# A change to a kernel

A Trainium2 kernel in raw Bass. Each change is traced through the code before it is run; then its result is given, and at the end why.

## The inputs

From the reference program:

~~~python
D_MODEL = 1024
BATCH = 1
SEQ = 1024
DEPTH = 1
DEC_BATCH = 8
DEC_SEQ = 1
PAST_LEN = 8192
PAGE_SIZE = 128
POOL_WIDTH = D_MODEL // 2
POOL_WINDOWS = (2, 4, 8, 16)
N_POOL_GROUPS = len(POOL_WINDOWS)
POOL_GROUP_DIM = POOL_WIDTH // N_POOL_GROUPS
POOL_STATE_LEN = max(POOL_WINDOWS) - 1
N_HEADS = 8
QK_NOPE_DIM = 64
QK_ROPE_DIM = 32
QK_HEAD_DIM = QK_NOPE_DIM + QK_ROPE_DIM
V_HEAD_DIM = 64
MLA_WIDTH = N_HEADS * V_HEAD_DIM
Q_LORA_RANK = 384
KV_LORA_RANK = 256
MIX_WIDTH = POOL_WIDTH + MLA_WIDTH
IN_WIDTH = POOL_WIDTH + Q_LORA_RANK + KV_LORA_RANK + QK_ROPE_DIM
D_FF = 2816
CONV_WIDTH = 3
CONV_STATE_LEN = CONV_WIDTH - 1
ROPE_BASE = 10000.0
RMS_EPS = 1e-6
Q_BLOCK = 128
kernel_name = "hymba_pool_mla_convffn_step"
~~~

The reference program's inputs, by name, type and shape:

~~~text
x_prompt: float32 [1, 1024, 1024]
x_sample: float32 [8, 1, 1024]
cache_ckv: float32 [1, 640, 128, 256]
cache_kpe: float32 [1, 640, 128, 32]
state_pool: float32 [1, 8, 15, 512]
state_conv: float32 [1, 8, 2, 2816]
page_table: int32 [8, 64]
g_mix: float32 [1, 1024]
w_in: float32 [1, 1024, 1184]
g_q_a: float32 [1, 384]
w_uq: float32 [1, 384, 768]
g_qn: float32 [1, 80]
g_kv_a: float32 [1, 256]
w_uk: float32 [1, 256, 8, 64]
g_kn: float32 [1, 80]
w_uv: float32 [1, 256, 8, 64]
w_pool: float32 [1, 4, 128, 128]
s_pool: float32 [1, 512]
g_out: float32 [1, 1024]
w_o: float32 [1, 1024, 1024]
g_ffn: float32 [1, 1024]
w_gate: float32 [1, 1024, 2816]
w_up: float32 [1, 1024, 2816]
conv_w: float32 [1, 3, 2816]
conv_b: float32 [1, 2816]
w_down: float32 [1, 2816, 1024]
~~~

## The kernel

This version passes the check below. Parts that the changes do not touch are left out, as marked.

~~~python
from contextlib import ExitStack
import math
import numpy as np
import concourse.bass as bass
from concourse import mybir
F32 = mybir.dt.float32
F32R = mybir.dt.float32r
I32 = mybir.dt.int32
ALU = mybir.AluOpType
ACT = mybir.ActivationFunctionType
AX = mybir.AxisListType
P = 128
# ... lines 13 to 15 left out
NB = 8
PAST = 8192
# ... lines 18 to 24 left out
NH, DN, DR, DV = 8, 64, 32, 64
DH = DN + DR
# ... lines 27 to 82 left out
def inputs_and_heads(nc, io, keep):
# ... lines 84 to 87 left out
    with ExitStack() as stack:
# ... lines 89 to 124 left out
        keep.counts = c.at("counts", [P, 4, 16], F32, free_raw + 4480)
# ... lines 126 to 148 left out
        keep.projected, keep.u_out, keep.kpe_out, keep.state_kept = projected, u_out, kpe_out, state_kept
        keep.u_kept, keep.q_kept, keep.kv_kept, keep.w_kv_in = u_kept, q_kept, kv_kept, w_kv_in
        keep.q_turned, keep.kv_turned, keep.stored_kv = q_turned, kv_turned, stored_kv
        keep.roped, keep.w_lo_done, keep.pages_in = roped, w_lo_done, pages_in
# ... lines 153 to 212 left out
        def _(act):
# ... lines 214 to 222 left out
            def hi(n):
                for half in range(2):
# ... lines 225 to 227 left out
                    nc.scalar.activation(hT_hi[:, n % 2, 4 * half:4 * half + 4, :],
                                         tr[:, half, :].rearrange("p (c t) -> p c t", t=P),
                                         ACT.Copy).then_inc(hi_done, 1)
            def latents(n):
# ... lines 232 to 242 left out
                nc.scalar.activation(u_nat[:, b, :], out[:, b, 0, 0:PW], ACT.Copy).then_inc(u_out, 1)
# ... lines 244 to 246 left out
            def kept_u(n):
                i, bu = ORDER[n], POST[n][0]
                act.wait_ge(u_turned, n + 1)
                if i < PT:
                    nc.scalar.activation(keep.uT[:, :, HIST + i * P:HIST + (i + 1) * P],
                                         tr[:, bu, :].rearrange("p (g t) -> p g t", t=P), ACT.Copy).then_inc(u_kept, 1)
                else:
                    nc.scalar.activation(keep.usT[:, :, :, HIST],
                                         tr[:, bu, :].rearrange("p (g t) -> p g t", t=P)[:, :, 0:NB],
                                         ACT.Copy).then_inc(u_kept, 1)
            def kept_latents(n):
# ... lines 258 to 260 left out
                nc.scalar.activation(keep.cqT[:, :, cols], tr[:, bq, 0:RQ].rearrange("p (g t) -> p g t", t=P),
                                     ACT.Copy).then_inc(q_kept, 1)
                act.wait_ge(kv_turned, n + 1)
                nc.scalar.activation(keep.ckvT[:, :, cols], tr[:, bk, 0:RK].rearrange("p (g t) -> p g t", t=P),
                                     ACT.Copy).then_inc(kv_kept, 1)
            def keep_state():
                act.wait_ge(state_turned, 1)
                nc.scalar.activation(keep.usT[:, :, :, 0:HIST],
                                     tr[:, 1, :].rearrange("p (g n) -> p g n", n=P)[:, :, 0:NB * HIST]
                                     .rearrange("p g (b r) -> p g b r", r=HIST), ACT.Copy).then_inc(state_kept, 1)
# ... lines 271 to 275 left out
            for k in range(DC):
                act.wait_ge(w_in[k % WB], 16 * (k // WB + 1))
                nc.scalar.activation(w_hi[:, k, :], w_raw[k % WB], ACT.Copy, scale=g_mix[:, k:k + 1]).then_inc(w_hi_done, 1)
# ... lines 279 to 511 left out
class Heads:
    HALF = 512
    def __init__(self, nc, io, keep, c, tr, out):
        self.nc, self.io, self.keep, self.T, self.out = nc, io, keep, tr, out
# ... lines 516 to 535 left out
        self.sq_k = place("sq_k", [P, NH * DN])
# ... lines 537 to 549 left out
        self.u_hi = [c.at(f"{n}_hi", [P, RK // P, NH * DN], F32R, half + 8 * D * i) for i, n in enumerate(("uk", "uv"))]
        self.u_lo = [c.at(f"{n}_lo", [P, RK // P, NH * DN], F32R, half + 8 * D * i + 4 * D) for i, n in enumerate(("uk", "uv"))]
# ... lines 552 to 566 left out
        keep.mask_in = c.sem("mask_in")
# ... lines 568 to 580 left out
    def sync(self, sp):
        nc, io, keep, consts = self.nc, self.io, self.keep, self.consts
        col = lambda ap, a, n: ap[0, a:a + n].rearrange("(p o) -> p o", o=1)
        sp.wait_ge(keep.projected, NT)
        with nc.allow_non_contiguous_dma(reason="gains as columns, a few hundred values"):
            for j, name in enumerate(("g_qn", "g_kn")):
                sp.dma_start(self.g_col[0:DN + HR, j:j + 1], col(io[name], 0, DN + HR)).then_inc(consts, 16)
                sp.dma_start(self.g_col[DN + HR:DH, j:j + 1], col(io[name], DN, HR)).then_inc(consts, 16)
            sp.dma_start(self.s_pool[:], io["s_pool"][0].rearrange("(g p) -> p g", p=P)).then_inc(consts, 16)
        sp.dma_start(self.w_pool[:], io["w_pool"][0].rearrange("g c d -> c g d")).then_inc(consts, 16)
        for j, name in enumerate(("g_qn", "g_kn")):
            sp.dma_start(self.g_row[:, j, 0:DN + HR], row_broadcast(io[name], DN + HR)).then_inc(consts, 16)
        sp.dma_start(keep.causal[:], io["causal"]).then_inc(keep.mask_in, 16)
    def project(self, pe, i, between=None):
        nc, keep, w_uk, w_uq = self.nc, self.keep, self.keep.w_uk, self.w_uq
# ... lines 596 to 638 left out
        nc, keep, T, number, units = self.nc, self.keep, self.T, self.number, self.units
# ... lines 640 to 690 left out
    def weights_hi(self, act, keep_last_u):
        nc, keep, G = self.nc, self.keep, 4 * DH
        act.wait_ge(keep.w_kv_in, 32)
        act.wait_ge(keep.projected, NT)
        nc.scalar.activation(self.u_hi[0][:], self.u_raw[0][:], ACT.Copy).then_inc(self.w_halved, 1)
# ... lines 696 to 698 left out
        for k in range(RQ // P):
            for g in range(2):
                nc.scalar.activation(self.uq_hi[2 * k + g], self.w_uq[:, k, g * G:(g + 1) * G], ACT.Copy)\
                  .then_inc(self.w_halved, 1)
    def latents_hi(self, act, i):
# ... lines 704 to 708 left out
        self.nc.scalar.activation(self.lat_hi[i % 2][:], self.lat[:, :, i * P:(i + 1) * P], ACT.Copy)\
          .then_inc(self.lat_hi_done, 1)
    def scalar(self, act, keep_last_u, keep_last_latents):
        nc, keep, T, number = self.nc, self.keep, self.T, self.number
        sq_q, sq_k, sq_e, kpe_ss, s_pool = self.sq_q, self.sq_k, self.sq_e, self.kpe_ss, self.s_pool
        step = Steps(act, self.act_step)
# ... lines 715 to 732 left out
        def keep_units(i, us):
            for u in us:
# ... lines 735 to 740 left out
                if u == 0:
                    nc.scalar.activation(keep.v[:, i, :], t[:, :], ACT.Copy).then_inc(self.unit_out, 1)
                elif u < 3:
                    nc.scalar.activation(keep.kT[:, hs, cols], heads, ACT.Copy).then_inc(self.unit_out, 1)
                else:
                    if i == 0 and u == 3:
                        act.wait_ge(self.gains, 1)
                    nc.scalar.activation(keep.qT[:, hs, cols], heads, ACT.Copy,
# ... lines 749 to 751 left out
        nc.scalar.activation(self.u_hi[1][:], self.u_raw[1][:], ACT.Copy).then_inc(self.w_halved, 1)
# ... lines 753 to 768 left out
        def keep_pooled(g, j):
            n = number["y", g, j]
            act.wait_ge(self.units, n + 1)
            nc.scalar.activation(keep.mixT[:, g, j * self.HALF:(j + 1) * self.HALF], T[:, n % 2, 0:self.HALF], ACT.Copy,
# ... lines 773 to 778 left out
        for g in range(4):
            last = nc.scalar.activation(keep.mixT[:, g, SEQ:TOK], T[:, n % 2, g * NB:(g + 1) * NB], ACT.Copy,
# ... lines 781 to 800 left out
    def vector(self, dve):
        nc, keep = self.nc, self.keep
# ... lines 803 to 805 left out
        step = Steps(dve, self.dve_step)
        def constants():
# ... lines 808 to 812 left out
            step(nc.vector.tensor_copy(g_row[:, :, DN + HR:DH], g_row[:, :, DN:DN + HR]))
# ... lines 814 to 819 left out
        def sums(i):
            dve.wait_ge(self.squared, i + 1)
            step(nc.vector.tensor_reduce(ss[:, 0, :], sq_q[:].rearrange("p (h d) -> p h d", d=DH), AX.X, ALU.add))
            step(nc.vector.tensor_reduce(ss[:, 1, :], sq_k[:].rearrange("p (h d) -> p h d", d=DN), AX.X, ALU.add))
# ... lines 824 to 826 left out
        def scale_heads(i):
# ... lines 828 to 839 left out
            rq = rs[:, 0:NH].unsqueeze(2).to_broadcast([P, NH, DH])
            rk = rs[:, NH:2 * NH].unsqueeze(2)
# ... lines 842 to 846 left out
            nc.vector.tensor_tensor(k_nat[:, b, :, 0:DN], K.rearrange("p (h d) -> p h d", d=DN),
                                    rk.to_broadcast([P, NH, DN]), ALU.mult)
            nc.vector.tensor_tensor(k_nat[:, b, :, DN:DH], keep.kpe[:, i:i + 1, :].to_broadcast([P, NH, DR]),
                                    rk.to_broadcast([P, NH, DR]), ALU.mult).then_inc(self.k_ready, 1)
# ... lines 851 to 877 left out
        step(nc.vector.tensor_tensor(keep.q_s[:], q_nat[0:NB, b], g_row[0:NB, 0:1, :].to_broadcast([NB, NH, DH]),
# ... lines 879 to 881 left out
    def gpsimd(self, pool):
        nc, keep, q_nat, rot = self.nc, self.keep, self.q_nat, self.rot
        step = Steps(pool, self.pool_step)
        def rotate(i):
            pool.wait_ge(self.q_scaled, i + 1)
            a, b_ = q_nat[:, i % 2, :, DN:DN + HR], q_nat[:, i % 2, :, DN + HR:DH]
            cos = keep.cos[:, i:i + 1, :].to_broadcast([P, NH, HR])
            sin = keep.sin[:, i:i + 1, :].to_broadcast([P, NH, HR])
# ... lines 890 to 899 left out
def attend_prompt(nc, io, keep):
    with ExitStack() as stack:
# ... lines 902 to 908 left out
        S = c.ps("S", [P, 2, SEQ])
        T = c.ps("T", [P, 2, 512])
        O = c.ps("O", [P, 2, 512])
        scored, masked, maxed, exped, normed = (c.sem(n) for n in ("scored", "masked", "maxed", "exped", "normed"))
# ... lines 913 to 922 left out
        w_ukT = [c.at(f"w_ukT{n}", [DN, NH, P], F32, keep.dead + 4 * D + 8 * D * n) for n in range(2)]
        mirrorT = c.at("mirrorT", [DN, NH, NB], F32, keep.dead + 40 * D)
# ... lines 925 to 947 left out
        def _(pool):
# ... lines 949 to 954 left out
            pool.dma_start(keep.q_dram.rearrange("b (h d) -> b h d", h=NH), keep.q_s[:, :, DN:DH]).then_inc(q_stored, 16)
            step(nc.gpsimd.memset(keep.s_new[:], MASKED))
            step(nc.gpsimd.tensor_scalar(off, keep.own[:], 1.0, -MASKED, ALU.subtract, ALU.mult))
            step(nc.gpsimd.tensor_tensor(mine, keep.own[:], keep.s_own[:].unsqueeze(1).to_broadcast([NB, NB, NH]),
# ... lines 959 to 975 left out
            nc.gpsimd.tensor_tensor(keep.w_row, keep.v_row, stat[BETA].unsqueeze(2).to_broadcast([NB, NH, DN]), ALU.mult)\
# ... lines 977 to 981 left out
            pool.dma_start(keep.w_mirror, row_broadcast(keep.w_dram[0:1, :], NH * DN)).then_inc(row_in, 16)
            pool.dma_start(keep.coef[:].rearrange("p b h -> p (b h)"), row_broadcast(keep.coef_dram, NB * NH))\
# ... lines 984 to 986 left out
            for ck in range(2):
                nc.gpsimd.tensor_tensor(keep.fresh[:, 0, ck, :].rearrange("p (h d) -> p h d", h=NH),
                                        keep.w_mirror.rearrange("p (h d) -> p h d", h=NH),
                                        keep.u[:, ck, 0, :].unsqueeze(2).to_broadcast([P, NH, DN]), ALU.mult)\
# ... lines 991 to 1001 left out
        def _(pe):
            def score(n):
# ... lines 1004 to 1011 left out
                last.then_inc(scored, 1)
            def prepare(u):
# ... lines 1014 to 1016 left out
                if what == "w":
                    for j in range(4):
                        h, ck = divmod(4 * k + j, 2)
                        last = nc.tensor.transpose(t[0:DN, j * P:(j + 1) * P], keep.w_uk[:, ck, h * DN:(h + 1) * DN],
                                                   keep.ident[:])
                elif what == "q":
                    pe.wait_ge(arm_made, 1)
                    for h in range(NH):
                        last = nc.tensor.transpose(t[0:DN, h * NB:(h + 1) * NB], keep.v_row[:, h, :],
# ... lines 1026 to 1068 left out
        def _(dve):
            step = Steps(dve, reflect_step)
            def reflect():
                q = keep.q_s[:, :, 0:DN]
# ... lines 1073 to 1077 left out
                step(nc.vector.tensor_tensor(keep.v_row, q, ge.unsqueeze(2).to_broadcast([NB, NH, DN]), ALU.mult))
# ... lines 1079 to 1082 left out
            def peak(n):
                _, i, _ = items[n]
                dve.wait_ge(scored, n + 1)
# ... lines 1086 to 1113 left out
        def _(act):
# ... lines 1115 to 1122 left out
            def keep_p(n):
                if n % 2 == 0 and n >= 4:
                    act.wait_ge(mixed, n // 2 - 1)
                for u in range(first_unit[n], end_unit[n]):
                    act.wait_ge(turned, u + 1)
                    dst, src = keep_unit(u)
                    nc.scalar.activation(dst, src, ACT.Copy).then_inc(kept, 1)
            def keep_out(s):
                hp, i, _ = items[2 * s]
                act.wait_ge(mixed, s + 1)
                nc.scalar.activation(keep.mixT[:, 4 + hp, i * P:(i + 1) * P], O[:, s % 2, 0:P], ACT.Copy)\
# ... lines 1134 to 1144 left out
            def keep_prepared(u):
# ... lines 1146 to 1148 left out
                if what == "w":
                    for ck in range(2):
                        last = nc.scalar.activation(w_ukT[ck][:, 2 * k:2 * k + 2, :],
                                                    t[0:DN].rearrange("p (a c k) -> p a c k", a=2, c=2)[:, :, ck, :], ACT.Copy)
                elif what == "q":
                    last = nc.scalar.activation(mirrorT[:].rearrange("p h b -> p (h b)"), t[0:DN, 0:NH * NB], ACT.Copy)
                else:
                    last = nc.scalar.activation(keep.u[:], t[:, 0:2 * NH * NB].rearrange("p (c h b) -> p c b h", c=2, h=NH),
                                                ACT.Copy)
                last.then_inc(kept, 1)
            def split_w(ck):
                act.wait_ge(w_made, ck + 1)
                nc.scalar.activation(keep.w_hi[:, 0, ck, :], keep.fresh[:, 0, ck, :], ACT.Copy).then_inc(w_hi_set, 1)
# ... lines 1162 to 1180 left out
TILES = PAST // P
PAIRS = TILES // 2
WIDE = NH * DN
RING = CHUNKS * 3 // 2
RAWS = (TILES + 1) * NH
CELLS = RAWS + 2 * TILES * NH + TILES
# ... lines 1187 to 1196 left out
    par = b % 2
# ... lines 1198 to 1207 left out
def cache_and_merge(nc, io, keep):
    START, PACE = 36, 7
    with ExitStack() as stack:
# ... lines 1211 to 1217 left out
        probs = c.at("probs", [P, TILES + 1, NH], F32, near + 32 * D)
        assert near + 32 * D + 4 * (TILES + 1) * NH <= wide
# ... lines 1220 to 1242 left out
        cut = [0, RAWS, RAWS + TILES * NH, RAWS + 2 * TILES * NH, CELLS]
        raw, rot, ss = (cells[:, :, cut[n]:cut[n + 1]].rearrange("p a (t h) -> p a t h", h=NH) for n in range(3))
# ... lines 1245 to 1250 left out
        head_rows = after("head_rows", [P, TILES, NH])
# ... lines 1252 to 1274 left out
        KS = banks[:, 0:4, :].rearrange("p (t a) n -> p t a n", a=2)
        KK, SQ = KS[:, :, 0, :], KS[:, :, 1, :]
# ... lines 1277 to 1287 left out
        keyed, squared, summed, scored = c.sem("keyed"), c.sem("squared"), c.sem("summed"), c.sem("scored")
# ... lines 1289 to 1322 left out
        keep.half_done, keep.h_lo_done, keep.x1_half, keep.x1_stored = half_done, h_lo_done, x1_half, stored
        keep.tiles_stored = [16 * len(range(n, NT, XS)) for n in range(XS)]
# ... lines 1325 to 1328 left out
        def _(sp):
# ... lines 1330 to 1357 left out
            sp.wait_ge(summed, NB * TILES)
# ... lines 1359 to 1370 left out
                if i + 3 < PT:
                    sp.wait_ge(half_done, 2 * i + 2)
                    load_m(i + 3)
                sp.wait_ge(x1_half, 2 * i + 2)
                sp.dma_start(keep.x_dram[i, 0:width(i), :], x[i % XS][0:width(i), :]).then_inc(stored[i % XS], 16)
                if i + XS < NT:
                    sp.wait_ge(normed, i + 1)
                    sp.wait_ge(stored[i % XS], 16 * (i // XS + 1))
                    if i + XS < PT:
                        load_x(i + XS)
                    else:
                        sp.dma_start(x[PT % XS][0:NB, :], io["x_sample"].rearrange("b s d -> (b s) d")).then_inc(x_in[PT % XS], 16)
                if i == HEADS_AT:
                    sp.wait_ge(head_out, 1)
                    mlp.load(sp, 0, 0)
                if i == TURN_AT:
                    mlp.load(sp, 1, 0)
            mlp.sync(sp)
            down.sync(sp)
            for n in range(XS):
                sp.wait_ge(stored[n], keep.tiles_stored[n])
        PARTS = ((0, TILES * 3 // 4), (TILES * 3 // 4, TILES))
        def sequences(eng, body, last=None):
            for b in range(NB):
                body(b % 2, b, b // 2)
        @block.gpsimd
        def _(pool):
            def chunk_sums(i):
                n = width(i)
                pool.wait_ge(mix_squared, i + 1)
                step(nc.gpsimd.tensor_tensor(msq[:, :, 0:2, 0:n], msq[:, :, 0:2, 0:n], msq[:, :, 2:4, 0:n], ALU.add))
                nc.gpsimd.tensor_tensor(msq[:, :, 0, 0:n], msq[:, :, 0, 0:n], msq[:, :, 1, 0:n], ALU.add)\
                  .then_inc(chunks_added, 1)
            step = Steps(pool, pool_step)
            def product(b, u):
                par, k, made = b % 2, 2 * (u % 4), b * PAIRS + u
                if u == 0:
                    pool.wait_ge(q_in[par], 16 * (b // 2 + 1))
                if u % 4 == 0:
                    pool.wait_ge(slot_in[par * CHUNKS + u // 4], 32 * (b // 2 + 1))
                if made >= 2:
                    pool.wait_ge(product_read, made - 1)
                keys = kpe[:, (b * CHUNKS + u // 4) % RING, k * DR:(k + 2) * DR].rearrange("p (k d) -> p k d", d=DR)
                nc.gpsimd.tensor_tensor(products[u % 2][:].rearrange("p (k h) d -> p k h d", h=NH),
                                        keys.unsqueeze(2).to_broadcast([P, 2, NH, DR]),
                                        q_row[par].rearrange("p (h d) -> p h d", d=DR).unsqueeze(1)
                                        .to_broadcast([P, 2, NH, DR]), ALU.mult).then_inc(product_made, 1)
            def tail_mean(b, a=0, z=TILES):
                mean = ss[:, b % 2, a:z]
                if b >= 1 and a == 0:
                    pool.wait_ge(shifted, b)
                pool.wait_ge(summed, b * TILES + z)
                pool.wait_ge(pe_summed, b * CHUNKS + z // 8)
                step(nc.gpsimd.tensor_tensor(mean, mean, kss[:, b % 2, a:z].unsqueeze(2)
                                             .to_broadcast([P, z - a, NH]), ALU.add))
# ... lines 1426 to 1431 stand in the diff
                pool.wait_ge(averaged, b + 1 + part)
                pool.wait_ge(guessed, b + 1 + part)
                step(newton_rsqrt(nc.gpsimd, step, guess[:, a:z], ss[:, b % 2, a:z], guess[:, a:z], tmp[:, a:z]))
            def tail_scale(b, a=0, z=TILES):
                step(nc.gpsimd.tensor_tensor(raw[:, b % 2, a:z], raw[:, b % 2, a:z], guess[:, a:z], ALU.mult))
            def tail_own(b):
                nc.gpsimd.tensor_copy(raw[:, b % 2, TILES, :], keep.s_new[:, b, :]).then_inc(complete, 1)
            def tail_shift(b):
                pool.wait_ge(reduced, b + 1)
                nc.gpsimd.tensor_tensor(raw[:, b % 2], raw[:, b % 2], top_all[:].unsqueeze(1)
                                        .to_broadcast([P, TILES + 1, NH]), ALU.subtract).then_inc(shifted, 1)
            def paced(b, n):
                pool.wait_ge(summed, (b - 1) * TILES + START + PACE * n // 2)
                gather(nc, io, keep, b, (n,))
            def sequence(par, b, r):
                for n in range(PAIRS):
                    if b == 0 and n % 4 == 0 and 4 <= n < 4 * (CHUNKS - 2):
                        pool.wait_ge(summed, 2 * n)
                        gather(nc, io, keep, 0, (n // 4 + 2,))
                    product(b, n)
                    if b >= 1:
                        if n == MEAN_AT:
                            tail_mean(b - 1)
                        if n == RAW_AT:
                            tail_raw(b - 1)
                        if n == NORM_AT:
                            tail_norm(b - 1)
                        if n == OWN_AT:
                            tail_scale(b - 1)
                            tail_own(b - 1)
                        if n == SHIFT_AT:
                            tail_shift(b - 1)
                    if b + 1 < NB and n in GATHER_AT:
                        if GATHER_AT[n][0] == 0:
                            if b == 0:
                                pool.wait_ge(keep.mixed_stored, 16 * (1 + NH // 2))
                            else:
                                pool.wait_ge(weighted, b)
                        for k in GATHER_AT[n]:
                            paced(b + 1, k)
                    if b == NB - 1 and n == 26:
                        tail_mean(b, *PARTS[0])
                        tail_raw(b, *PARTS[0])
                    if b == NB - 1 and n == 29:
                        tail_norm(b, 0, *PARTS[0])
                        tail_scale(b, *PARTS[0])
            gather(nc, io, keep, 0, (1, 2))
            sequences(pool, sequence)
            chunk_sums(0)
            b = NB - 1
            tail_mean(b, *PARTS[1])
            tail_raw(b, *PARTS[1])
            tail_norm(b, 1, *PARTS[1])
            tail_scale(b, *PARTS[1])
            tail_own(b)
# ... lines 1487 to 1492 left out
        def _(pe):
# ... lines 1494 to 1510 left out
                    pe.wait_ge(reduced, b)
                nc.tensor.transpose(topT, top[:], keep.ident[:]).then_inc(top_turned, 1)
            def spread_top(b):
                pe.wait_ge(diag_set, b + 1)
                nc.tensor.matmul(spread, keep.ones[0:NH, :], diag[:], start=True, stop=True).then_inc(top_spread, 1)
            def keys(par, b, n):
                pe.wait_ge(lo_done, b * PAIRS + n + 1)
                for t in range(2):
                    if n >= 1 or b > 0:
                        pe.wait_ge(scored, b * TILES + 2 * n + t - 1)
                    terms = [(x, w, ck) for ck in range(2) for x, w in ((hi, w_hi), (hi, w_lo), (lo, w_hi))]
                    for m, (x, w, ck) in enumerate(terms):
                        last = nc.tensor.matmul(KK[:, t, :], x[:, n % 2, t, ck, :], w[:, par, ck, :],
                                                start=(m == 0), stop=(m == 5))
                    last.then_inc(keyed, 1)
            def weigh(par, b):
                pe.wait_ge(probs_done, b + 1)
                if b > 0:
                    pe.wait_ge(ctx_out, b)
                for t in range(TILES + 1):
                    q = t % 4
                    v = lat[par][t // 8][:, (t % 8) * RK:(t % 8 + 1) * RK] if t < TILES else keep.ckv_s[:]
                    last = nc.tensor.matmul(CT[q * 32:q * 32 + NH, 0:RK], probs[:, t, :], v, start=(t < 4),
                                            stop=(t >= TILES - 3))
                last.then_inc(weighted, 1)
            def sequence(par, b, r):
                first, final = (b == n for n in (0, NB - 1))
                if first:
                    turn(par, b, r, 0)
                for n in range(PAIRS):
                    if n == 0 and not first:
                        pe.wait_ge(w_set, b)
                    if n == 11 and not first:
                        turn_top(b - 1)
                    if n == 13 and not first:
                        spread_top(b - 1)
                    if n == 18 and not first:
                        weigh(1 - par, b - 1)
                    if n + 1 < PAIRS:
                        turn(par, b, r, n + 1)
                    elif not final:
                        turn(1 - par, b + 1, r + par, 0)
                    keys(par, b, n)
            def sum_squares(i):
                n = width(i)
                pe.wait_ge(chunks_added, i + 1)
                if i >= 1:
                    pe.wait_ge(mix_averaged, i)
                for a in range(2):
                    last = nc.tensor.matmul(SS[0:n, a, :], msq[:, a, 0, 0:n], keep.ones[:], start=True, stop=True)
                last.then_inc(mix_summed, 1)
            def project(i, a):
                n = width(i)
                pe.wait_ge(m_lo_done, i + 1)
                if i >= 1:
                    pe.wait_ge(x1_half, 2 * i - 1 + a)
                else:
                    pe.wait_ge(summed, NB * TILES - 1 + a)
                for k in range(4 * a, 4 * a + 4):
                    for q, (h, w) in enumerate(((mixed_hi(i), w_o_hi), (mixed_hi(i), w_o_lo), (mixed_lo(i), w_o_hi))):
                        for g in range(2):
                            if i == 0 and q == 0:
                                pe.wait_ge(w_o_lo_done, 2 * k + g + 1)
                            last = nc.tensor.matmul(OUT[0:n, a, g, :], h[:, k, 0:n], w[:, k, g * 512:(g + 1) * 512],
                                                    start=(k == 4 * a and q == 0), stop=(k == 4 * a + 3 and q == 2))
                    if i == 0 and k == 1:
                        sum_squares(0)
                    if i == 1 and k == 0:
                        sum_squares(1)
                    if i == 1 and k == 1:
                        spread_top(NB - 1)
                    if k == 5 and i >= 1:
                        turn_hidden(i - 1)
                    if k == 6 and 1 <= i < NT - 1:
                        sum_squares(i + 1)
                last.then_inc(half_done, 1)
            def turn_hidden(i):
                n = width(i)
                pe.wait_ge(normed, i + 1)
                if i == 0:
                    pe.wait_ge(lo_done, NB * PAIRS)
                if i == PT:
                    for k in range(DC):
                        last = nc.tensor.transpose(T[:, 0, k * NB:(k + 1) * NB], h2[0:n, k * P:(k + 1) * P],
                                                   keep.ident[0:n, 0:n])
                    last.then_inc(h_turned, 1)
                    return
                for u in range(2):
                    if i >= 1:
                        pe.wait_ge(h_lo_done, 2 * i - 1 + u)
                    for j in range(4):
                        k = 4 * u + j
                        last = nc.tensor.transpose(T[:, u, j * P:j * P + n], h2[0:n, k * P:(k + 1) * P], keep.ident[0:n, 0:n])
                    last.then_inc(h_turned, 1)
            def fold_heads():
                pe.wait_ge(totalled, NB)
                pe.wait_ge(ctx_out, NB)
                nc.tensor.matmul(L, keep.ones[:], keep.total[:].rearrange("p b h -> p (b h)"), start=True, stop=True)\
                  .then_inc(sums_made, 1)
                for b in range(NB):
                    for ck in range(2):
                        last = nc.tensor.matmul(F[:, b, ck, :], keep.ctx[:, b, ck * P:(ck + 1) * P], keep.fold[:],
                                                start=True, stop=True)
                last.then_inc(folded, 1)
            def heads():
                pe.wait_ge(fold_out, 1)
                pe.wait_ge(w_uv_in, 16)
                for h in range(NH):
                    for ck in range(2):
                        last = nc.tensor.matmul(O[:, h * DV:(h + 1) * DV], ctxT[:, ck, h, :],
                                                keep.w_uv[:, ck, h * DV:(h + 1) * DV], start=(ck == 0), stop=(ck == 1))
                last.then_inc(head_out, 1)
            def turn_heads():
                pe.wait_ge(head_normed, 1)
                for g in range(4):
                    last = nc.tensor.transpose(OT[:, g * NB:(g + 1) * NB], out[:, g * P:(g + 1) * P],
# ... lines 1627 to 1647 left out
        def _(act):
            def sequence(par, b, r):
                later = b > 0
                for n in range(PAIRS):
                    act.wait_ge(turned, b * PAIRS + n + 1)
                    if n >= 2 or later:
                        act.wait_ge(keyed, b * TILES + 2 * n - 2)
                    nc.scalar.activation(hi[:, n % 2], TT[:, n % 2, :].rearrange("p (t c k) -> p t c k", t=2, c=2),
                                         ACT.Copy).then_inc(hi_done, 1)
# ... lines 1657 to 1677 left out
            def split_w_o(j):
                k, g = divmod(j, 2)
                act.wait_ge(w_o_in[g], 16 * (k + 1))
                if j == 0:
                    act.wait_ge(weighted, NB - 1)
                nc.scalar.activation(w_o_hi[:, k, g * 512:(g + 1) * 512], w_raw[g][:], ACT.Copy,
                                     scale=keep.g_out[:, k:k + 1]).then_inc(w_o_hi_done, 1)
            def square_mixed(i):
                n = width(i)
                if i < PT:
                    act.wait_ge(m_in[i % 3], 16 * (i // 3 + 1))
                else:
                    act.wait_ge(m_s_in, 16)
                    act.wait_ge(head_kept, 1)
                if i >= 1:
                    act.wait_ge(mix_summed, i)
                nc.scalar.activation(msq[:, :, :, 0:n].rearrange("p a k t -> p (a k) t"), mixed(i)[:], ACT.Square)\
                  .then_inc(mix_squared, 1)
            def split_mixed(i):
                if 2 <= i < PT:
                    act.wait_ge(half_done, 2 * i - 2)
                nc.scalar.activation(mixed_hi(i)[:], mixed(i)[:], ACT.Copy).then_inc(m_hi_done, 1)
            def guess_mixed(i):
                act.wait_ge(mix_averaged, i + 1)
                mix_steps(nc.scalar.activation(mix_log[:], mix_mean[:], ACT.Ln))
                nc.scalar.activation(mix_guess[:], mix_log[:], ACT.Exp, scale=-0.5).then_inc(mix_guessed, 1)
            def norm(i):
                n = width(i)
                act.wait_ge(x1_half, 2 * i + 2)
                if i >= 1:
                    act.wait_ge(h_turned, 2 * i)
                norm_steps(nc.scalar.activation(h2[0:n], x[i % XS][0:n], ACT.Square, accum_out=ssx[0:n, i:i + 1]))
                norm_steps(nc.scalar.activation(x_log[0:n], ssx[0:n, i:i + 1], ACT.Ln, bias=eps[0:n], scale=1.0 / D))
                nc.scalar.activation(x_guess[0:n], x_log[0:n], ACT.Exp, scale=-0.5).then_inc(x_guessed, 1)
            def hidden_hi(i):
                n = width(i)
                if i == 0:
                    act.wait_ge(weighted, NB)
                if i == PT:
                    act.wait_ge(h_turned, 2 * i + 1)
                    nc.scalar.activation(keep.h_hi[:, :, SEQ:TOK], T[:, 0, 0:DC * NB].rearrange("p (c t) -> p c t", t=NB),
                                         ACT.Copy).then_inc(h_hi_done, 1)
                    return
                for u in range(2):
                    act.wait_ge(h_turned, 2 * i + u + 1)
                    nc.scalar.activation(keep.h_hi[:, 4 * u:4 * u + 4, i * P:i * P + n],
                                         T[:, u, :].rearrange("p (c t) -> p c t", t=P)[:, :, 0:n],
                                         ACT.Copy).then_inc(h_hi_done, 1)
            def square_rotary(par, b, n):
                act.wait_ge(slot_in[par * CHUNKS + n], 32 * (b // 2 + 1))
                if n >= 1 or b > 0:
                    act.wait_ge(pe_summed, b * CHUNKS + n)
                nc.scalar.activation(kpe_sq[:].rearrange("p k d -> p (k d)"), kpe[:, (b * CHUNKS + n) % RING, :], ACT.Square)\
                  .then_inc(kpe_squared, 1)
            def squares(par, b, n):
                for t in range(2):
                    act.wait_ge(keyed, b * TILES + 2 * n + t + 1)
# ... lines 1735 to 1740 stand in the diff
            def guess_norms(b, part=0, a=0, z=TILES):
                act.wait_ge(averaged, b + 1 + part)
                nc.scalar.activation(tmp[:, a:z], ss[:, b % 2, a:z], ACT.Ln).then_inc(act_step, 1)
                act.wait_ge(act_step, b + 1 + part)
                nc.scalar.activation(guess[:, a:z], tmp[:, a:z], ACT.Exp, scale=-0.5).then_inc(guessed, 1)
            def exp(par, b):
                act.wait_ge(shifted, b + 1)
                if b > 0:
                    act.wait_ge(weighted, b)
                nc.scalar.activation(probs[:], raw[:, par], ACT.Exp).then_inc(probs_done, 1)
            sequences(act, sequence)
            squares(1, NB - 1, PAIRS - 1)
            for j in range(len(HALF_AT), 2 * DC):
                split_w_o(j)
                if j == 2 * DC - 2:
                    guess_norms(NB - 1, 1, *PARTS[1])
            mix_steps, norm_steps = Steps(act, mix_step), Steps(act, norm_step)
            act.wait_ge(eps_set, 1)
            guess_mixed(0)
            square_mixed(1)
            split_mixed(1)
            for i in range(NT):
                if i + 1 < NT:
                    guess_mixed(i + 1)
                norm(i)
                if i == 0:
                    exp(1, NB - 1)
                if i == FOLD_AT:
                    act.wait_ge(folded, 1)
                    act.wait_ge(sums_read, 1)
                    nc.scalar.activation(ctxT.rearrange("p c h b -> p b c h"), F, ACT.Copy).then_inc(fold_out, 1)
                if i + 2 < NT:
                    square_mixed(i + 2)
                    split_mixed(i + 2)
                if i == PT - 1:
                    mlp.hi(act, 0, 16)
                hidden_hi(i)
            mlp.scalar(act, lambda: down.hi(act, 0))
            down.scalar(act)
        @block.vector
        def _(dve):
            def refresh(b, ck):
                if ck == 0:
                    dve.wait_ge(w_in, 16 * b)
                    if b > 1:
                        dve.wait_ge(keyed, b * TILES - TILES)
                nc.vector.tensor_tensor(fresh[:, b % 2, ck, :].rearrange("p (h d) -> p h d", h=NH),
                                        w_row.rearrange("p (h d) -> p h d", h=NH),
                                        keep.u[:, ck, b, :].unsqueeze(2).to_broadcast([P, NH, DN]), ALU.mult)\
                  .then_inc(w_step, 1)
            def refresh_sum(b, ck):
                dve.wait_ge(w_step, 2 * (b - 1) + ck + 1)
                nc.vector.tensor_tensor(fresh[:, b % 2, ck, :], fresh[:, b % 2, ck, :], keep.w_uk[:, ck, :], ALU.add)\
                  .then_inc(w_made, 1)
            def refresh_lo(b, ck):
# ... lines 1796 to 1800 left out
            def sequence(par, b, r):
                later = b > 0
                for n in range(PAIRS):
                    dve.wait_ge(hi_done, b * PAIRS + n + 1)
                    if n >= 2 or later:
                        dve.wait_ge(keyed, b * TILES + 2 * n - 2)
# ... lines 1807 to 1843 left out
                n = width(i)
                dve.wait_ge(mix_summed, i + 1)
                if i >= 1:
                    dve.wait_ge(mix_guessed, i)
                nc.vector.tensor_scalar(mix_mean[0:n], SS[0:n, :, 0], 1.0 / PW, EPS, ALU.mult, ALU.add)\
                  .then_inc(mix_averaged, 1)
                dve.wait_ge(mix_averaged, i + 1)
                dve.wait_ge(mix_guessed, i + 1)
                steps(newton_rsqrt(nc.vector, steps, r_mix[:, i % 2], mix_mean[:], mix_guess[:], mix_log[:]))
            def add(i, a):
                n = width(i)
                xs = x[i % XS][0:n]
                if a == 0:
                    dve.wait_ge(x_in[i % XS], 16 * (i // XS + 1))
                else:
                    dve.wait_ge(x1_half, 2 * i + 1)
                dve.wait_ge(half_done, 2 * i + a + 1)
                nc.vector.scalar_tensor_tensor(out=xs, in0=OUT[0:n, a].rearrange("p g n -> p (g n)"),
                                               scalar=r_mix[0:n, i % 2, a:a + 1], in1=xs,
                                               op0=ALU.mult, op1=ALU.add).then_inc(x1_half, 1)
            def norm_x1(i):
                n = width(i)
                dve.wait_ge(x_guessed, i + 1)
                steps(nc.vector.tensor_scalar(x_mean[0:n], ssx[0:n, i:i + 1], 1.0 / D, EPS, ALU.mult, ALU.add))
                steps(newton_rsqrt(nc.vector, steps, r_x1[0:n], x_mean[0:n], x_guess[0:n], x_log[0:n]))
                nc.vector.scalar_tensor_tensor(out=h2[0:n], in0=x[i % XS][0:n], scalar=r_x1[0:n], in1=g_ffn[0:n],
                                               op0=ALU.mult, op1=ALU.mult).then_inc(normed, 1)
            def hidden_lo(i):
                n = width(i)
                if i == PT:
                    dve.wait_ge(h_hi_done, 2 * i + 1)
                    nc.vector.tensor_tensor(keep.h_lo[:, :, SEQ:TOK], T[:, 0, 0:DC * NB].rearrange("p (c t) -> p c t", t=NB),
                                            keep.h_hi[:, :, SEQ:TOK].bitcast(F32), ALU.subtract).then_inc(h_lo_done, 1)
                    return
                for u in range(2):
                    dve.wait_ge(h_hi_done, 2 * i + u + 1)
                    nc.vector.tensor_tensor(keep.h_lo[:, 4 * u:4 * u + 4, i * P:i * P + n],
                                            T[:, u, :].rearrange("p (c t) -> p c t", t=P)[:, :, 0:n],
                                            keep.h_hi[:, 4 * u:4 * u + 4, i * P:i * P + n].bitcast(F32),
                                            ALU.subtract).then_inc(h_lo_done, 1)
            def head_sums():
                dve.wait_ge(sums_made, 1)
                dve.wait_ge(folded, 1)
                nc.vector.tensor_tensor(own, keep.own[:], L[0:NB].rearrange("p (b h) -> p b h", h=NH), ALU.mult)\
                  .then_inc(sums_read, 1)
                dve.wait_ge(sums_read, 1)
                steps(nc.vector.tensor_reduce(total, own.rearrange("p b h -> p h b"), AX.X, ALU.add))
                steps(nc.vector.reciprocal(inv, total))
            def head_norm():
                dve.wait_ge(head_out, 1)
                nc.vector.tensor_tensor(out.rearrange("p (h d) -> p h d", d=DV), O.rearrange("p (h d) -> p h d", d=DV),
                                        inv.unsqueeze(2).to_broadcast([NB, NH, DV]), ALU.mult).then_inc(head_normed, 1)
            def head_keep():
                dve.wait_ge(head_turned, 1)
                nc.vector.tensor_copy(m_s[:, 4:8, :].rearrange("p g b -> p (g b)"), OT).then_inc(head_kept, 1)
# ... lines 1899 to 1906 stand in the diff
                dve.wait_ge(product_made, b * PAIRS + u + 1)
                nc.vector.tensor_reduce(rot[:, par, 2 * u:2 * u + 2, :].rearrange("p t h -> p (t h)"), products[u % 2][:],
                                        AX.X, ALU.add).then_inc(product_read, 1)
            def rotary_sums(par, b, n):
                dve.wait_ge(kpe_squared, b * CHUNKS + n + 1)
                nc.vector.tensor_reduce(kss[:, par, 8 * n:8 * n + 8], kpe_sq[:], AX.X, ALU.add)\
                  .then_inc(pe_summed, 1)
            def tail(par, b, n):
                if n == TOP_AT:
                    dve.wait_ge(complete, b + 1)
                    nc.vector.tensor_reduce(top[:], raw[:, par].rearrange("p t h -> p h t"), AX.X, ALU.max)\
                      .then_inc(maxed, 1)
                elif n == PEAK_AT:
                    dve.wait_ge(top_turned, b + 1)
                    nc.vector.tensor_reduce(peak[:], topT, AX.X, ALU.max).then_inc(peaked, 1)
                    dve.wait_ge(peaked, b + 1)
                    nc.vector.tensor_scalar(diag[:], keep.ident[0:NH, 0:NH], peak[:], None, ALU.mult)\
                      .then_inc(diag_set, 1)
                elif n == SPREAD_AT:
                    dve.wait_ge(top_spread, b + 1)
                    nc.vector.tensor_copy(top_all[:], spread).then_inc(reduced, 1)
                elif n == TOTAL_AT:
                    dve.wait_ge(probs_done, b + 1)
                    nc.vector.tensor_reduce(keep.total[:, bass.ds(b, 1), :].rearrange("p o h -> p (o h)"),
                                            probs[:].rearrange("p t h -> p h t"), AX.X, ALU.add)\
                      .then_inc(totalled, 1)
                elif n == CTX_AT:
                    dve.wait_ge(weighted, b + 1)
                    nc.vector.tensor_scalar(keep.ctx[:, bass.ds(b, 1), :].rearrange("p o c -> p (o c)"), CT[:, 0:RK],
                                            1.0, None, ALU.mult).then_inc(ctx_out, 1)
            step = Steps(dve, dve_step)
            nc.vector.memset(CT[:], 0.0)
            sequences(dve, sequence)
            sums(1, NB - 1, PAIRS - 1)
            for u in range(PAIRS - PRODUCT_LAG, PAIRS):
                rotary_scores(1, NB - 1, u)
            for j in range(len(HALF_AT), 2 * DC):
                split_w_o(j)
            steps = Steps(dve, add_step)
            nc.vector.memset(eps[:], EPS).then_inc(eps_set, 1)
            dve.wait_ge(g_ffn_in, 16)
            average_mixed(0)
            for i in range(NT):
                add(i, 0)
                if i == 0:
                    tail(1, NB - 1, TOP_AT)
                    split_mixed(1)
                if 1 <= i < NT - 1:
                    average_mixed(i + 1)
                if i == TURN_AT:
                    head_keep()
                add(i, 1)
                if i == 0:
                    average_mixed(1)
# ... lines 1961 to 1979 left out
class GateAndUp:
    def __init__(self, nc, io, keep, c):
        self.nc, self.io, self.keep = nc, io, keep
        at, newc_size = keep.after_uv, (4 * FC * (2 + NB) + 31) // 32 * 32
        self.free = at + newc_size + 4 * FC * TOK
        keep.newc = c.at("newc", [P, FC, 2 + NB], F32, at)
        keep.gT = c.at("gT", [P, FC, TOK], F32, at + newc_size)
# ... lines 1987 to 1997 left out
        self.raw = (keep.gate_raw, up_raw[:])
# ... lines 1999 to 2012 left out
        keep.down_in = [c.sem(f"down_in{n}") for n in range(2)]
        keep.mlp = self
# ... lines 2015 to 2019 left out
    def load(self, sp, kind, f):
        w = self.io[("w_gate", "w_up")[kind]][0].rearrange("(k p) n -> p k n", p=P)
        sp.dma_start(self.raw[kind], w[:, :, bass.ds(f * P, P)]).then_inc(self.raw_in[kind], 16)
    def sync(self, sp):
        io, keep, rows = self.io, self.keep, self.rows
# ... lines 2025 to 2028 left out
        for par in range(2):
# ... lines 2030 to 2036 left out
        nc, keep, GU = self.nc, self.keep, (self.G, self.U)
# ... lines 2038 to 2066 left out
    def hi(self, act, kind, n_in):
        act.wait_ge(self.raw_in[kind], n_in)
        self.nc.scalar.activation(self.w_hi[kind], self.raw[kind], ACT.Copy).then_inc(self.hi_done[kind], 1)
    def scalar(self, act, before_last_exp):
        nc, keep = self.nc, self.keep
# ... lines 2072 to 2076 left out
        def chunk(f, first, last):
# ... lines 2078 to 2080 left out
            nc.scalar.activation(self.gate[:, 2:2 + TOK].rearrange("p (j t) -> p j t", j=3), self.G, ACT.Copy)\
# ... lines 2082 to 2092 left out
    def lo(self, dve, kind, f):
        dve.wait_ge(self.hi_done[kind], f + 1)
        self.nc.vector.tensor_tensor(self.w_lo[kind], self.raw[kind], self.w_hi[kind].bitcast(F32),
                                     ALU.subtract).then_inc(self.lo_done[kind], 1)
    def vector(self, dve, before_last_sigmoid):
        nc, keep = self.nc, self.keep
# ... lines 2099 to 2147 left out
class Down:
# ... lines 2149 to 2157 left out
    def __init__(self, nc, io, keep, c):
        self.nc, self.io, self.keep = nc, io, keep
# ... lines 2160 to 2164 left out
        self.raw = [keep.down_raw[:, 0, :], keep.down_raw[:, 1, :]] + [more[:, n, :] for n in range(self.RING - 2)]
# ... lines 2166 to 2195 left out
    def sync(self, sp):
        RING = self.RING
        sp.wait_ge(self.keep.mlp.ready[1], FC)
        for m, (q, f) in enumerate(self.chunks):
# ... lines 2200 to 2205 left out
            sp.dma_start(self.raw[m % RING], self.io["w_down"][0, f * P:(f + 1) * P, :]).then_inc(self.w_in[m % RING], 16)
    def gpsimd(self, pool):
        io, keep, y, y_s, RUNS = self.io, self.keep, self.y, self.y_s, self.RUNS
# ... lines 2209 to 2243 left out
    def tensor(self, pe):
        nc, keep, mlp, RUNS, GROUP = self.nc, self.keep, self.keep.mlp, self.RUNS, self.GROUP
# ... lines 2246 to 2253 left out
        def decode(m, f):
# ... lines 2255 to 2257 left out
            for n in range(self.QUARTERS):
                rows, cols = self.quarter(n)
                last = nc.tensor.matmul(self.S_OUT[rows], keep.gT[:, f, SEQ:TOK], self.raw[m % self.RING][:, cols],
# ... lines 2261 to 2288 left out
    def scalar(self, act):
        nc, keep = self.nc, self.keep
        def keep_new(us):
            for u in us:
                a, z = self.NEW[u]
                act.wait_ge(self.new_turned, u + 1)
                nc.scalar.activation(self.new_rows[:, a * P:z * P], self.T[u % 2][0:2 + NB, 0:(z - a) * P], ACT.Copy)\
# ... lines 2296 to 2300 left out
    def hi(self, act, m):
        nc, keep = self.nc, self.keep
# ... lines 2303 to 2309 left out
        nc.scalar.activation(self.w_hi[b], self.raw[m % self.RING], ACT.Copy).then_inc(self.w_hi_done, 1)
        nc.scalar.activation(self.g_hi[b][:, 0:(z - a) * P], keep.gT[:, f, a * P:z * P], ACT.Copy)\
          .then_inc(self.g_hi_done, 1)
    def lo(self, dve, m):
        nc, keep = self.nc, self.keep
# ... lines 2315 to 2317 left out
        nc.vector.tensor_tensor(self.w_lo[b], self.raw[m % self.RING], self.w_hi[b].bitcast(F32),
# ... lines 2319 to 2352 left out
def program(nc, io):
    with ExitStack() as stack:
        c = Ctx(nc, stack, "keep")
        keep = Keep()
        SEMAPHORES.taken = []
        keep.slot_in = [nc.alloc_semaphore(f"keep_slot_in{n}") for n in range(2 * CHUNKS)]
        keep.mixed_stored = nc.alloc_semaphore("keep_mixed_stored")
        keep.mixed_dram = nc.dram_tensor("mixed_scratch", (P, MIX // P, TOK), F32, kind="Internal").ap()
        keep.w_dram = nc.dram_tensor("mirror_scratch", (NB, NH * DN), F32, kind="Internal").ap()
        keep.coef_dram = nc.dram_tensor("coef_scratch", (NB, NH), F32, kind="Internal").ap()
        keep.q_dram = nc.dram_tensor("rotary_scratch", (NB, NH * DR), F32, kind="Internal").ap()
        keep.x_dram = nc.dram_tensor("x_scratch", (NT, P, D), F32, kind="Internal").ap()
        keep.ident = c.sb("ident", [P, P])
        keep.ones = c.sb("ones", [P, P])
        keep.sub_row = c.sb("sub_row", [P, 1])
        keep.fold = c.sb("fold", [P, NH])
        keep.own = c.sb("own", [NB, NB, NH])
        keep.g_out = c.sb("g_out", [P, DC])
        keep.total = c.sb("total", [P, NB, NH])
        keep.ctx = c.sb("ctx", [P, NB, RK])
        keep.q_s = keep.ctx[0:NB].rearrange("p b c -> p (b c)")[:, NH * DH:2 * NH * DH].rearrange("p (h d) -> p h d", h=NH)
        rows = keep.ctx[0:NB].rearrange("p b c -> p (b c)")
        keep.v_row = rows[:, 0:NH * DN].rearrange("p (h d) -> p h d", h=NH)
        keep.mirror = rows[:, NH * DN:NH * DN + 11 * NH].rearrange("p (n h) -> p n h", h=NH)
        keep.scratch = rows[:, NH * DN + 11 * NH:NH * DN + 11 * NH + 2 * NB * NH]
        keep.w_row = rows[:, 2 * NH * DH:2 * NH * DH + NH * DN].rearrange("p (h d) -> p h d", h=NH)
        keep.w_uv = c.sb("w_uv", [P, RK // P, NH * DV])
        keep.w_mirror = keep.w_uv[:, 1, :]
        keep.after_uv = nc.sbuf_base
        keep.gate_raw = keep.w_uv[:].rearrange("p c (a n) -> p (c a) n", n=P)
        keep.down_raw = keep.ctx[:].rearrange("p (t a) c -> p t (a c)", t=2)
        with ExitStack() as attention:
            c = Ctx(nc, attention, "attn")
            keep.w_uk = c.sb("w_uk", [P, RK // P, NH * DN])
# ... lines 2387 to 2393 left out
            keep.coef = c.sb("coef", [P, NB, NH])
            keep.ckv_s = c.sb("ckv_s", [P, RK])
            keep.spare_end = nc.sbuf_base
            with ExitStack() as late:
# ... lines 2398 to 2404 left out
                with ExitStack() as mid:
# ... lines 2406 to 2422 left out
                    keep.w_hi = far.at("w_hi", [P, 2, 2, NH * DN], F32R, keep.dead)
                    keep.w_lo = far.at("w_lo", [P, 2, 2, NH * DN], F32R, keep.dead + 8 * D)
                    keep.fresh = far.at("fresh", [P, 2, 2, NH * DN], F32, keep.dead + 8 * D)
# ... lines 2426 to 2480 left out
~~~

## The check

Each version is built for the chip and then run in the instruction-level simulator with its race detector on. The run must end, and the outputs must be finite and agree with the reference within bounds. A version can fail by a data race, a semaphore race, a deadlock, NaN or inf, wrong values, a read of memory that it has not written, or a refusal by the build. The simulator fills memory that was never written with NaN and refuses most reads of bytes that still belong to an earlier tile.

## Change 1, to the kernel above

~~~diff
--- before.py
+++ after.py
@@ -1426,6 +1426,8 @@
                 nc.gpsimd.tensor_scalar(mean, mean, 1.0 / DH, EPS, ALU.mult, ALU.add).then_inc(averaged, 1)
             def tail_raw(b, a=0, z=TILES):
                 pool.wait_ge(scored, b * TILES + z)
+                step(nc.gpsimd.tensor_tensor(raw[:, b % 2, a:z], raw[:, b % 2, a:z],
+                                             keep.coef[:, b, :].unsqueeze(1).to_broadcast([P, z - a, NH]), ALU.mult))
                 pool.wait_ge(product_read, b * PAIRS + z // 2)
                 step(nc.gpsimd.tensor_tensor(raw[:, b % 2, a:z], raw[:, b % 2, a:z], rot[:, b % 2, a:z], ALU.add))
             def tail_norm(b, part=0, a=0, z=TILES):
@@ -1735,6 +1737,8 @@
                     if n >= 1 or b > 0:
                         act.wait_ge(summed, b * TILES + 2 * n + t - 1)
                     nc.scalar.activation(SQ[:, t, :], KK[:, t, :], ACT.Square).then_inc(squared, 1)
+                    nc.scalar.activation(raw[:, par, 2 * n + t, :], KK[:, t, :].rearrange("p (h d) -> p h d", d=DN)[:, :, 0],
+                                         ACT.Copy).then_inc(scored, 1)
             def split_w(b, ck):
                 act.wait_ge(w_made, 2 * (b - 1) + ck + 1)
                 nc.scalar.activation(w_hi[:, b % 2, ck, :], fresh[:, b % 2, ck, :], ACT.Copy).then_inc(w_hi_set, 1)
@@ -1899,8 +1903,6 @@
             def sums(par, b, n, tiles=(0, 1)):
                 for t in tiles:
                     dve.wait_ge(squared, b * TILES + 2 * n + t + 1)
-                    nc.vector.tensor_tensor(raw[:, par, 2 * n + t, :], KK[:, t, :].rearrange("p (h d) -> p h d", d=DN)[:, :, 0],
-                                            keep.coef[:, b, :], ALU.mult).then_inc(scored, 1)
                     nc.vector.tensor_reduce(ss[:, par, 2 * n + t, :], SQ[:, t, :].rearrange("p (h d) -> p h d", d=DN),
                                             AX.X, ALU.add).then_inc(summed, 1)
             def rotary_scores(par, b, u):
~~~

### Trace

1. Hunks in order.
 - `tail_raw` (Pool): a new in-place multiply of `raw[:, b % 2, a:z]` by `keep.coef[:, b, :]`, after the `scored` wait and before the rotary add.
 - `squares` (ACT): a new Copy from `KK[:, t, :]`, element 0 of each head, into `raw[:, par, 2n+t, :]`, incrementing `scored`.
 - `sums` (DVE): the multiply that read KK and coef, wrote `raw` and incremented `scored` is gone. The reduce of SQ with `summed` stays.

2. Is the Pool multiply legal and correct? `raw` and `coef` are both in SBUF, so GpSimd touches no PSUM. Shapes are [P, z-a, 8] on each side. The value was k·coef and then + rot; now k is copied, multiplied by coef, and rot is added. The parts 0..48 and 48..64 for b=7 are disjoint, so nothing is scaled twice. `tail_own` writes row 64 afterwards, unscaled, as before. `step(...)` wraps both in-place operations as it does their neighbours. The arithmetic closes.

3. Who writes `coef`, and does it live long enough? `pool.dma_start(keep.coef...)` fills it in the earlier phase. The last read moves from DVE's last `sums` to Pool's `tail_raw(7, 48, 64)`. SP passes `sp.wait_ge(summed, NB * TILES)` without awaiting that Pool read. The loads that follow are left out, so no overwrite of coef is shown.

4. Are `scored` counts intact? ACT increments once per tile: 1 and 2 for b=0 n=0; 33 and 34 at n=16; 511 and 512 for b=7 n=31. All increments come from one queue. `pool.wait_ge(scored, b * TILES + z)` needs 64 for b=0 and 512 at the end. Both are reached, and the order is monotone.

5. Can the new ACT copy deadlock with PE? Keys for tile m (from 1) wait for `scored` m-1. Tile m's copy follows its `keyed` m+1 and `summed` m-1 waits. Inside `sums`, DVE's `summed` waits only for `squared`. The chain runs forward, so there is no cycle.

6. Does `scored` still protect KK between pairs? PE's wait before tile 2n+t demands `scored` 2n+t-1, which is the copy of tile 2n+t-2 in the same bank. The Trainium skill's PSUM page calls ScalarE's queue strict FIFO, and the older Square precedes that copy on it. The copy is the last KK reader for the tile, so inside the loop this closes.

7. Is `raw[par]` free when ACT writes for b? Sequence b-2's last readers are DVE's max, Pool's shift and ACT's exp. `exp` waits `shifted`, which follows `reduced` and the max, and it is earlier on ACT. With probs read from `raw` by exp, and its `probs_done` awaited by PE's `weigh` ahead of later `keyed` counts that ACT awaits before the Copy, this closes.

8. What else relied on `summed` implying that KK was read? Before, DVE issued the KK multiply ahead of the reduce, so `summed` followed both. Now it proves only `squared` and the SQ read. `project(0, a)` has `pe.wait_ge(summed, NB * TILES - 1 + a)`, then writes `OUT[0:n, a, g, :]`. The allocation of OUT is left out, but this wait by tile parity fits four banks shared as KK0, SQ0 for a=0 and KK1, SQ1 for a=1.

9. Numbers for a=0: PE needs `summed` 511. ACT for tile 510 issues Square (`squared` 511), then Copy from KK0 (`scored` 511). DVE waits `squared` 511, reduces SQ0 and raises `summed` to 511. Nothing in that chain awaits the Copy. PE's last `scored` wait, in keys(7, 31) with t=1, is 448+62+1-1 = 510, which covers tiles through 509.

10. Does another wait in `project(0, 0)` close it? `m_lo_done` 1: ACT's printed tail after `sequences` has `guess_mixed(0)`, `square_mixed(1)` and `split_mixed(1)` but no `split_mixed(0)`, so the split of tile 0 stands before `squares(1, NB - 1, PAIRS - 1)`. `w_o_lo_done` 1 at k=0, g=0 concerns j=0; the tail loop starts at `len(HALF_AT)`, so a nonempty HALF_AT puts j=0 before those squares too. HALF_AT's value is left out. Neither wait then covers the tile 510 copy.

11. For a=1, `summed` 512 likewise leaves copy 511 out, but k=4 needs `w_o_lo_done` 9, perhaps from a split after the squares. That half may be ordered; a=0 is not helped.

12. Would timing hide it? The copy of 8 columns likely ends before DVE's 512-element reduce, so values probably come out right. The order is still missing: a TensorE write against a ScalarE read in one bank, which the skill's PSUM page lists as a collision when simultaneous.

13. Weighing: arithmetic, counts and `raw` reuse close. The open fault is PE's first projection write into KK0 against ACT's copy of tile 510, resting on the inferred sharing of OUT. A race detector that asks for an order should report it first.

Verdict before the run: it fails with a data race (chance of passing: 27 in 100).

### Result

The version failed with a data race.

~~~text
PsumBankConflict: PSUM bank conflict (core 0): PE WRITE(ca_banks) and the earlier Activation READ(ca_banks) both use PSUM bank 0, partitions 0-31, and nothing orders them: the earlier instruction is Activation instruction #1849 and engine PE is only synchronized with Activation instructions through #1848.
Prior Instruction I-18512 : ACT Activation out=[dt.float32@ca_cells_5494_set+2104:[[3216, 128], [1, 8]]] in=[dt.float32@ca_banks_set:[[4096, 128], [64, 8]], 0, 1, 0] func=ActivationFunctionType.Copy  update:S[ca_scored]++1
Current Instruction I-12933 :  PE Matmult wait:S[ca_w_o_lo_done]>=1 out=[dt.float32@ca_banks_set:[[4096, 128], [1, 512]]] in=[dt.float32r@ca_w_o_hi_5474_set:[[8192, 128], [1, 512]], dt.float32r@ca_m0_hi_5491_set:[[1024, 128], [1, 128]]] start_tensor_calc=True stop_tensor_calc=False tile_size=(128, 128) tile_position=(0, 0) 
~~~

## Trying a fix

Step 9 found this fault. PE's Matmult on ca_banks, bank 0, writes OUT for a=0, and Activation instruction #1849 is the Copy that raises ca_scored. The printed ca_w_o_lo_done wait reaches Activation only through #1848. The repair owes scored 511 and 512, beside the summed waits that cover SQ.

~~~diff
--- before.py
+++ after.py
@@ -1569,4 +1569,5 @@
                 else:
                     pe.wait_ge(summed, NB * TILES - 1 + a)
+                    pe.wait_ge(scored, NB * TILES - 1 + a)
                 for k in range(4 * a, 4 * a + 4):
                     for q, (h, w) in enumerate(((mixed_hi(i), w_o_hi), (mixed_hi(i), w_o_lo), (mixed_lo(i), w_o_hi))):
~~~

For a=0, scored 511 covers the copy of tile 510; for a=1, 512 covers tile 511. Both copies precede ACT's tail and need nothing from project, so no cycle arises. The increment to 512, uncounted by the first wait, follows the counted ones on one queue. The remaining risk is in left-out lines: loads behind SP's summed wait may reuse bytes of coef, which Pool now reads later. That seems the smaller likelihood. Chance of passing: 83 in 100.

The patched version passed the check.

The run confirms that PE's missing order after ACT's copies was the fault, and that no second one shows in the simulator; the patched version was not run on a chip. The sentence in the try that gives #1848 as the reach of the `ca_w_o_lo_done` wait misreads the message: #1848 is how far PE is synchronized with Activation by all its waits. The printed `squares` puts the Square of tile 510 just before the Copy, and `summed` 511 covers that Square. The patch cures it and keeps the whole change. The wait for 512 may be more order than needed, since no run tested a=1 alone. The forecast's worry about `coef` was a guess at left-out lines; the passing check reported nothing there.

## Why change 1 failed

The rule comes from the message and from the Trainium skill's PSUM page: accesses of two engines are guarded by bank and quadrant. Before the change, DVE issued the KK multiply ahead of the reduce that raises `summed`, so one DVE count stood for both reads.

The collision that the page names, of a TensorE write and a ScalarE read, needs the two to be simultaneous; without an order, a write that landed before the Copy read its element would also spoil the value. The short Copy likely ends before the 512-element reduce, so harm on a chip is possible but not run.

The trace in hindsight. The forecast of the trace was right. Steps 8 and 9 decided it, with the pair, counts and bank inferred correctly.

Step 5 is false as numbered in "Keys for tile m (from 1) wait for `scored` m-1". Its three counts fit tiles numbered from 0. Numbered from 1, tile m waits for `scored` m-2, and its copy follows `keyed` m and `summed` m-2. The guard `if n >= 1 or b > 0` also skips the first two tiles of b=0. The finding of no cycle stands.

Steps 8 and 10 rested on left-out lines: the allocation of OUT and the value of HALF_AT. The message puts OUT for a=0 in bank 0 with KK0, and shows that no wait before that write reaches the Copy; it does not give the value of HALF_AT. Step 11's doubt about a=1 is not settled by the message; the patched version waits for `scored` 512 there anyway. The passing result also supports steps 2, 3 and 7 in the simulator.

To carry over. When a read moves to another engine, list every later wait that used the old engine's counter as proof of that read, including the one before the next phase's first write into the same bank or bytes. Check that the access behind each wait is still ordered after the new reader, by that wait or by another.
